# A change to a kernel

A Trainium2 kernel in raw Bass. Each change is traced through the code before it is run; then its result is given, and at the end why.

## The inputs

From the reference program:

~~~python
D_MODEL = 1024
BATCH = 1
SEQ = 2048
DEPTH = 1
MLA_HEADS = 4
QK_NOPE_DIM = 128
QK_ROPE_DIM = 64
QK_DIM = QK_NOPE_DIM + QK_ROPE_DIM
V_HEAD_DIM = 128
Q_LORA_RANK = 512
KV_LORA_RANK = 256
MLA_WIDTH = MLA_HEADS * V_HEAD_DIM
ROPE_THETA = 10000.0
Q_BLOCK = 128
POOL_WINDOWS = (2, 4, 8, 16)
POOL_GROUPS = len(POOL_WINDOWS)
POOL_WIDTH = D_MODEL - MLA_WIDTH
POOL_GROUP_DIM = POOL_WIDTH // POOL_GROUPS
MIX_WIDTH = MLA_WIDTH + POOL_WIDTH
IN_SPLITS = (Q_LORA_RANK, KV_LORA_RANK, QK_ROPE_DIM, MLA_WIDTH, POOL_WIDTH, POOL_WIDTH)
IN_WIDTH = sum(IN_SPLITS)
RMS_EPS = 1e-6
LN_EPS = 1e-5
N_META = 16
MIX_WIDTH_2 = D_MODEL
ATTN_WIDTH = MIX_WIDTH_2 // 2
HGRN_WIDTH = MIX_WIDTH_2 - ATTN_WIDTH
ATTN_HEADS = 8
ATTN_HEAD_DIM = ATTN_WIDTH // ATTN_HEADS
KV_RANK = 128
IDX_HEADS = 4
IDX_DIM = 64
TOPK_MAX = 256
HGRN_EXPAND = 128
HGRN_HEADS = HGRN_WIDTH // HGRN_EXPAND
HGRN_CHUNK = 64
REL_BUCKETS = 32
REL_MAX_DIST = 128
DN_ALPHA = (2 * DEPTH) ** 0.25
EPS = 1e-6
def setup_inputs(seed=0):
    out = dict(first_inputs(seed))
    for name, value in second_inputs(seed + 1).items():
        if name != "x":
            out[name + "_2"] = value
    return out
def setup_inputs(seed=0):
    import zlib
    import numpy as np
    out = dict(_drawn_inputs(seed))
    spreads = {}
    factors = {'q_norm_g': 8.0,
     'w_uq': 3.011,
     'kv_norm_g': 8.0,
     'pool_scale': 3.042,
     'ln_b': 2.718,
     'meta_tokens_2': 7.056,
     'rel_bias_2': 8.0,
     'kv_norm_g_2': 8.0,
     'hgrn_norm_g_2': 2.89,
     'ln_b_2': 2.676}
    for name, (base, spread) in spreads.items():
        noise = np.random.default_rng([zlib.crc32(name.encode()), seed]).standard_normal(out[name].shape)
        drawn = base * np.exp(spread * noise) if base else spread * noise
        out[name] = __import__('jax').numpy.asarray(drawn.astype(out[name].dtype))
    for name, factor in factors.items():
        out[name] = (out[name] * factor).astype(out[name].dtype)
    return out
~~~

## The kernel

This version passes the check below. Parts that the changes do not touch are left out, as marked.

~~~python
import concourse.bass as bass
import numpy as np
from concourse import mybir
from contextlib import ExitStack
D = 1024
S = 2048
P = 128
KC = D // P
TB = 512
G = S // TB
NB = S // P
BG = TB // P
H1 = 4
QR, KVR = 512, 256
ROPE = 64
QK_DIM = 192
RMS_EPS, LN_EPS = 1e-6, 1e-5
ALPHA = 2.0 ** 0.25
POOL_W = (2, 4, 8, 16)
HALO = 16
META = 16
H2, DH2 = 8, 64
HI = 4
TOPK = 256
H3 = 4
LEVELS = (64, 32, 16, 8, 4, 2, 1)
NEAR = 2 * P
# ... lines 28 to 30 left out
RING = 6
SLOTS = 4
# ... lines 33 to 53 left out
QUAD = 32
PARTS = P // QUAD
# ... lines 56 to 71 left out
    for st in mla_steps(g):
# ... lines 73 to 79 left out
def query_tiles(g):
# ... lines 81 to 90 left out
    yield from [("u", g, j) for j in range(4)]
    yield from [("q_nope", g, h) for h in range(H1)]
# ... lines 93 to 100 stand in the diff
META_TILES = ([("t5_row",), ("m_c",), ("m_c_sq",), ("m_v",), ("m_kh",), ("1mean", G - 1)] + [("m_f", h) for h in range(H3)] + [("1var", G - 1)]
# ... lines 102 to 140 left out
    st, after = plain[n], plain[n + 1]
# ... lines 142 to 149 left out
    for n, st in enumerate(plain):
# ... lines 151 to 167 left out
    kind, g = step[0], step[1]
# ... lines 169 to 180 left out
    if kind in ("2square", "2scale", "2store", "begun", "range", "bracket", "round", "ranked", "h_inverse"):
# ... lines 182 to 195 left out
def prob_tiles(i):
    return -(-(i + 1) // BG)
# ... lines 198 to 210 left out
PAIRS = H2 // 2
# ... lines 212 to 249 left out
    for st in attention_steps(g):
# ... lines 251 to 283 left out
        for step in second_steps(g):
# ... lines 285 to 287 left out
    return tiles
# ... lines 289 to 294 stand in the diff
        return ("w_in_kv", name[2])
    if kind == "krope":
        return ("w_in_kv", 2)
    if kind in ("xq", "gate_a", "u", "gate_b"):
# ... lines 299 to 308 stand in the diff
        return ("w_in2", SECOND_CHUNKS["c"])
    if kind == "m_f":
        return ("w_in2", SECOND_CHUNKS["f"] + name[1])
# ... lines 312 to 319 stand in the diff
            out.append((("w_uv",) + name[1:2], "w_uv", 0, name if name[0] == "m_v" else ("v2", name[1], BG - 1)))
# ... lines 321 to 325 left out
def program(nc, A, out_t):
    f32, bf16, i32 = mybir.dt.float32, mybir.dt.bfloat16, mybir.dt.int32
    ALU, ACT, AX = mybir.AluOpType, mybir.ActivationFunctionType, mybir.AxisListType
    u8, u16 = mybir.dt.uint8, mybir.dt.uint16
# ... lines 330 to 337 stand in the diff
            return ctx.enter_context(nc.semaphore(name))
        def alloc(stack, name, shape, dt=f32):
            return stack.enter_context(nc.sbuf_tensor(name, shape, dt))
        ring = [alloc(ctx, f"weights{i}", [P, KC * P]) for i in range(SLOTS)]
# ... lines 342 to 344 left out
        eps = alloc(ctx, "eps", [P, 2])
        even_odd = [alloc(ctx, f"group_{n}", [P, KC, TB]) for n in ("even", "odd")]
        y_all = alloc(ctx, "y_all", [P, KC, TB])
# ... lines 348 to 355 stand in the diff
        one = ExitStack()
# ... lines 357 to 359 left out
        q_nope = alloc(one, "q_nope", [P, H1, TB])
        q_rope = alloc(one, "q_rope", [P, H1, TB // 2])
        lat = alloc(one, "lat", [P, 4, TB])
        turns = alloc(one, "turns", [P, 2, TB])
# ... lines 364 to 371 left out
        mask = alloc(one, "mask", [P, 2, S], bf16)
# ... lines 373 to 385 left out
        bias = alloc(two, "bias", [P, H2, NEAR])
        state = alloc(two, "state", [P, H3, P])
        index = alloc(two, "index", [P, 2 * S])
        sel = alloc(two, "sel", [P, 2, S], bf16)
# ... lines 390 to 419 left out
        INDEX_END = 2 * S - 5 * P
        c_g = index[:, INDEX_END:INDEX_END + TB]
# ... lines 422 to 426 left out
        def probs_of(g, u, e):
            n = keys_of(BG * g + u // PAIRS)
            if g == 0:
                at = (u % 4) * 1024 + e * TB
                return index[:, at:at + n]
            if g == 1:
                y_flat = y_all[:, 0:4, :].rearrange("p k t -> p (k t)")
                of, at = ((index, S), (y_flat, 0) if u < PAIRS else (probs, S), (probs, 0))[u % 3]
# ... lines 435 to 442 left out
        def x_of(g):
# ... lines 444 to 449 stand in the diff
            return y_of(g)[:, 2:4, :]
        def near_of(g):
            return x_of(g)[:, 0:4, :].rearrange("p k t -> p (k t)").rearrange("p (h n) -> p h n", h=H2)
        def index_of(i):
            g, b = i // BG, i % BG
            n = keys_of(i)
            at = keys_of(i - 1) if b % 2 else 0
# ... lines 457 to 468 left out
        banks = [ctx.enter_context(nc.psum_tensor(f"bank{i}", [P, TB], f32)) for i in range(RING)]
        o_acc = [ctx.enter_context(nc.psum_tensor(f"o_acc{i}", [P, TB], f32)) for i in range(2)]
        tile_ready = sem("tile_ready")
        drained = [sem(f"drained{i}") for i in range(RING)]
        w_here = [sem(f"w_here{i}") for i in range(SLOTS)]
# ... lines 474 to 483 left out
        k_normed = sem("k_normed")
        q_normed = sem("q_normed")
# ... lines 486 to 494 left out
        y1_made = sem("y1_made")
        centred = sem("centred")
        squared = sem("squared")
        scaled = sem("scaled")
# ... lines 499 to 503 left out
        std_read = sem("std_read")
        c_normed = sem("c_normed")
# ... lines 506 to 513 left out
        h_free = sem("h_free")
# ... lines 515 to 527 left out
        row_max2 = sem("row_max2")
# ... lines 529 to 534 left out
        y2_made = sem("y2_made")
# ... lines 536 to 539 left out
        tail_centred = sem("tail_centred")
        tail_scaled = sem("tail_scaled")
        sum_step = sem("sum_step")
        ln_summed = sem("ln_summed")
# ... lines 544 to 549 stand in the diff
            def step(eng, ins):
                count[0] += 1
                ins.then_inc(semaphore, 1)
                eng.wait_ge(semaphore, count[0])
            return step
        def wait_x(eng, g, before):
            eng.wait_ge(x_here[g % 2], 32 * (before + 1 - (g % 2 == 0)))
# ... lines 557 to 568 stand in the diff
        def unit_no(g, u):
            return len(mla_units(0)) * g + u
        def by_quarter(ap):
# ... lines 572 to 603 stand in the diff
                wait_tile(eng, "2var", g - 1)
            else:
                wait_tile(eng, "1var", G - 1)
# ... lines 607 to 620 left out
        def _(sp):
# ... lines 622 to 630 left out
            sent = 0
            for name, arr, idx, _ in STREAM:
# ... lines 633 to 636 left out
                if name[0] == "xq" and name[2] == 0:
                    if name[1] == 0:
                        wait_tile(sp, "krope", G - 2)
                        load_x(0, A["x_t"])
                if name[0] == "1out" and name[2] == 0 and name[1] + 1 < G:
                    if name[1] == 0:
                        wait_tile(sp, "krope", G - 1)
# ... lines 644 to 651 stand in the diff
                    sp.wait_ge(stored, 16 * (G - 1))
                    load_x(0, x1_t)
                if name[0] == "2out" and name[2] == 0:
                    if name[1] + 1 < G:
                        if name[1] == 0:
                            sp.wait_ge(stored, 16 * G)
# ... lines 658 to 663 left out
                if name[0] == "f" and name[2] == 2 and name[1] + 1 < G:
                    of = slice(name[1] * TB, (name[1] + 1) * TB)
                    wait_drained(sp, "ki", name[1])
                    sp.dma_start(ki_rows[:, of], ki[:, of]).then_inc(ki_stored, 16)
                if name[0] == "2out" and name[2] == 4 and name[1] + 1 < G:
                    sp.wait_ge(ki_stored, 16 * (name[1] + 1))
                    sp.wait_ge(y2_made, BG * (name[1] + 1))
                    sp.dma_start(ki[:, 0:(name[1] + 1) * TB], ki_rows[:, 0:(name[1] + 1) * TB]).then_inc(ki_loaded, 16)
                if sent == SLOTS:
                    for dst, const in first_constants:
# ... lines 674 to 681 stand in the diff
                    sp.dma_start(vec[:], A["vec"]).then_inc(vec_here, 16)
            for c in range(KC):
                sp.wait_ge(x_out, 2 * G + c)
                sp.dma_start(out_t[:, c, (G - 1) * TB:], x_of(G - 1)[:, c, :]).then_inc(stored2, 16)
            sp.wait_ge(stored2, 16 * (G - 1 + KC))
        def wait_mid(eng, g, r, half):
# ... lines 688 to 700 left out
        def _(pool):
            step = counter(pool_step)
            sum_of = counter(sum_step)
# ... lines 704 to 712 stand in the diff
                ins.then_inc(ln_summed, 1)
# ... lines 714 to 736 left out
            def halve_half(g, r, half):
                bs = halves_of(g)[half]
                of = slice(bs[0], bs[-1] + 1)
                seen, part, taken, base = counts[:, of, r], brk[:, 2, of], brk[:, 3, of], brk[:, 4, of]
# ... lines 741 to 749 left out
                halve_of(pool, pool.tensor_tensor(taken, taken, steps_[:, of, r], ALU.mult))
                pool.tensor_tensor(mids[:, of, r + 1], taken, base, ALU.add).then_inc(half_mid_made[half], 1)
# ... lines 752 to 762 stand in the diff
                sum_query_squares(g)
                if g > 0:
                    sum_squares("1", g - 1, sq_view(probs))
                for j in range(4):
                    wait_drained(pool, "u", g, j)
                    step(pool, pool.tensor_copy(u_in[:, j, 0:HALO], halo[:, j, :]))
                    src = u_in[:, j, :]
                    for s in range(j + 1):
# ... lines 771 to 777 left out
                        src = dst
                    ins.then_inc(win_summed, 1)
# ... lines 780 to 785 stand in the diff
            sum_squares("1", G - 1, y_all)
            for g in range(G):
# ... lines 788 to 806 left out
                for b in range(BG):
# ... lines 808 to 811 left out
                    for h in range(H2):
                        if b > 0:
# ... lines 814 to 819 stand in the diff
            step = counter(act_step)
# ... lines 821 to 825 left out
            def latents(tag, g, features, sq, gain, before, at=0):
                for j in features:
# ... lines 828 to 836 left out
                    elif j == 0 and before is not None:
                        wait_tile(act, *before)
                    drains(A_(lat[:, at + j, :], bank(tag, g, j)[:], ACT.Copy, scale=vec[:, gain + j:gain + j + 1]), tag, g, j)
            def root(name, width, e, free=None):
# ... lines 841 to 847 stand in the diff
                def kv_latents(a, features):
                    latents("kv", a, features, prob_t, VEC["kv_g"], ("v", a - 2, BG - 1) if a > 1 else None, 2 * (a % 2))
                if g == 0:
# ... lines 851 to 857 stand in the diff
                    latents("xq", 0, range(1), y_of(0), VEC["q_g"], None)
# ... lines 859 to 865 left out
            def gain_and_store(tag, g, dst, signal):
                gain, shift = (VEC["ln_g"], VEC["ln_b"]) if tag == "1" else (VEC["ln_g2"], VEC["ln_b2"])
                act.wait_ge(scaled, g + 1 + (0 if tag == "1" else G))
                for c in range(KC):
                    ins = A_(x_of(g)[:, c, :], x_of(g)[:, c, :], ACT.Identity, scale=vec[:, gain + c:gain + c + 1],
                             bias=vec[:, shift + c:shift + c + 1])
# ... lines 872 to 876 left out
            for g in range(G):
# ... lines 878 to 884 left out
                for j in range(4):
                    wait_tile(act, "gate_a", g, j)
                    drains(A_(gate[:, j, :], bank("gate_a", g, j)[:], ACT.Silu), "gate_a", g, j)
                if g > 0:
                    gain_and_store("1", g - 1, x1_t, stored)
                for j in range(4):
                    wait_tile(act, "u", g, j)
                    drains(A_(u_in[:, j, HALO:], bank("u", g, j)[:], ACT.Copy), "u", g, j)
                for h in range(H1):
                    wait_tile(act, "q_nope", g, h)
                    drains(A_(q_nope[:, h, :], bank("q_nope", g, h)[:], ACT.Copy), "q_nope", g, h)
                for j in range(4):
                    wait_tile(act, "gate_b", g, j)
                    drains(A_(y_of(g)[:, 4 + j, :], bank("gate_b", g, j)[:], ACT.Silu), "gate_b", g, j)
# ... lines 899 to 942 left out
                    wait_tile(act, "index", i, c, h)
# ... lines 944 to 971 left out
            for g in range(G):
                he = he_of(g)
                for st in second_steps(g):
# ... lines 975 to 1017 left out
                    elif kind == "c":
                        wait_tile(act, *st)
                        step(act, A_(o_sb[:], bank(*st)[:], ACT.Square))
                        drains(A_(c_g, bank(*st)[:], ACT.Copy, scale=vec[:, VEC["kv_g2"]:VEC["kv_g2"] + 1]), *st)
# ... lines 1022 to 1028 stand in the diff
                    elif kind == "qa":
                        wait_tile(act, *st)
                        drains(A_(qa[:, st[2], :], bank(*st)[:], ACT.Copy, scale=DH2 ** -0.5), *st)
# ... lines 1032 to 1074 left out
                        wait_tile(act, "p2_t", i, 2 * p + e, c)
# ... lines 1076 to 1109 left out
        def _(dve):
# ... lines 1111 to 1156 left out
            def wide(ap, n):
                return ap.unsqueeze(1).broadcast_to([P, n, TB])
# ... lines 1159 to 1164 left out
                step(dve, V.tensor_reduce(same[:, c * QUAD:(c + 1) * QUAD], ident[:].rearrange("p (c n) -> p n c", n=QUAD), AX.X, ALU.add))
# ... lines 1166 to 1174 stand in the diff
                    wait_tile(dve, "k_nope", g, h)
# ... lines 1176 to 1180 left out
            def bias_of(n):
                scale = -QK_DIM ** -0.5
# ... lines 1183 to 1188 left out
                for c in range(PARTS):
                    at = 16 + PARTS * (n % 2)
                    V.tensor_tensor(stat[c * QUAD:(c + 1) * QUAD, at:at + PARTS], both[0:QUAD, :], third[0:QUAD, :],
                                    ALU.min).then_inc(row_max, 1)
            for g in range(G):
                rope_args(G + g, g)
                if g > 0:
# ... lines 1196 to 1203 stand in the diff
                    rotate("q_rope", g, pair)
# ... lines 1205 to 1213 left out
                for j, w in enumerate(POOL_W):
                    dve.wait_ge(win_summed, 4 * g + j + 1)
                    src, u = u_sum[:, j % 2, HALO:], u_in[:, j, HALO:]
# ... lines 1217 to 1220 left out
                for j in range(4):
                    wait_tile(dve, "mix", g, j)
                    wait_drained(dve, "gate_b", g, j)
                    ps = VEC["pool_scale"] + j
                    drains(V.scalar_tensor_tensor(out=y_of(g)[:, 4 + j, :], in0=bank("mix", g, j)[:], scalar=vec[:, ps:ps + 1],
                                                  in1=y_of(g)[:, 4 + j, :], op0=ALU.mult, op1=ALU.mult), "mix", g, j)
                units = mla_units(g)
                dve.wait_ge(pool_step, POOL_STEPS * (g + 1))
                if g == 0:
                    for r in range(PARTS):
                        mask_of(0, r)
                for st in mla_steps(g):
                    kind = st[0]
# ... lines 1234 to 1266 left out
                    elif kind == "blend":
                        i = st[1]
                        at = (i % BG) * P
                        wait_tile(dve, "share1_t", i)
                        share = o_sb[:].rearrange("p (h t) -> p h t", h=H1)
                        drains(V.tensor_tensor(share, bank("share1_t", i)[:].rearrange("p (h t) -> p h t", h=H1),
                                               gate[:, :, at:at + P], ALU.mult), "share1_t", i)
                        wait_drained(dve, "share1_t", i)
# ... lines 1275 to 1280 stand in the diff
            wait_tile(dve, "t5_row")
            step(dve, V.tensor_copy(stat[0:H2, 40:41], bank("t5_row")[0:H2, 0:1]))
            drains(V.tensor_scalar(t5_row, bank("t5_row")[0:H2, 0:3 * P], stat[0:H2, 40:41], None, ALU.subtract), "t5_row")
# ... lines 1284 to 1471 left out
            for g in range(G):
                he, ha, near = he_of(g), ha_of(g), near_of(g)
                for st in second_steps(g):
# ... lines 1475 to 1483 left out
                    elif kind == "begun":
# ... lines 1485 to 1489 left out
                            wait_drained(dve, "hq", g, 2 * pair + e)
# ... lines 1491 to 1499 stand in the diff
                            step(dve, V.tensor_copy(ki[e * DH2:(e + 1) * DH2, g * TB:(g + 1) * TB], bank(*st)[0:DH2, :]))
# ... lines 1501 to 1574 left out
                for st in attention_steps(g):
# ... lines 1576 to 1597 left out
                            wait_tile(dve, "p2_t", before, 2 * q + 1, prob_tiles(before) - 1)
# ... lines 1599 to 1603 left out
                            wait_tile(dve, "s2", i, h, c)
                            if c == len(chunks):
                                dve.wait_ge(near_made, H2 * i + h + 1)
                            drains(V.tensor_tensor_reduce(out=probs_of(g, u, e)[:, at:at + wide_], in0=bank("s2", i, h, c)[:, 0:wide_],
                                                          in1=add, scale=1.0, scalar=-HUGE, op0=ALU.add, op1=ALU.max,
                                                          accum_out=mx[:, h, 1 + c:2 + c]), "s2", i, h, c)
# ... lines 1610 to 1638 left out
                    elif kind == "blend":
# ... lines 1640 to 1644 left out
                        drains(V.tensor_tensor(share, bank("share_t", i)[:].rearrange("p (j t) -> p j t", j=PAIRS),
                                               gate[:, :, b * P:(b + 1) * P], ALU.mult), "share_t", i)
                        wait_drained(dve, "share_t", i)
# ... lines 1648 to 1667 stand in the diff
            done = [0]
# ... lines 1669 to 1693 stand in the diff
                    ins = M(bank(*name)[part, :], ring[n % SLOTS][:, k * P + part.start:k * P + part.stop], rhs[:, k, :],
                            start=(k < 2), stop=(k >= chunks - 2))
                ins.then_inc(tile_ready, 1)
# ... lines 1697 to 1744 left out
            for g in range(G):
# ... lines 1746 to 1780 left out
                for st in mla_steps(g):
# ... lines 1782 to 1815 left out
                    elif kind == "share":
# ... lines 1817 to 1819 left out
                        M(bank("share1_t", i)[:], ones[:], spread_1.rearrange("p n q -> p (n q)"), start=True, stop=True)\
# ... lines 1821 to 1834 stand in the diff
                claim(*name)
                for k in range(KC):
                    ins = M(bank(*name)[:, 0:META], w[:, k * P:(k + 1) * P], x_meta[:, k, :], start=(k == 0), stop=(k == KC - 1))
                ins.then_inc(tile_ready, 1)
# ... lines 1839 to 1892 left out
            for g in range(G):
# ... lines 1894 to 1999 left out
                for st in attention_steps(g):
# ... lines 2001 to 2038 left out
                            ins = nc.tensor.transpose(bank("p2_t", i, h, c)[:, (k % BG) * P:(k % BG + 1) * P],
                                                      probs_of(g, u, e)[:, k * P:(k + 1) * P], ident[:])
# ... lines 2041 to 2070 left out
                    elif kind == "shares":
                        i = st[1]
                        pe.wait_ge(shares_made, i + 1)
                        claim("share_t", i)
# ... lines 2075 to 2084 stand in the diff
def tiled(w, cols):
# ... lines 2086 to 2104 left out
    for pair in range(2):
# ... lines 2106 to 2134 left out
        "w_out2": np.stack([tiled(np.asarray(inp["w_out_2"])[0], c * P + ar(P)) for c in range(KC)]),
# ... lines 2136 to 2153 left out
        "w_out": np.stack([tiled(np.asarray(inp["w_out"]), c * P + ar(P)) for c in range(KC)]),
# ... lines 2155 to 2168 left out
~~~

## The check

Each version is built for the chip and then run in the instruction-level simulator with its race detector on. The run must end, and the outputs must be finite and agree with the reference within bounds. A version can fail by a data race, a semaphore race, a deadlock, NaN or inf, wrong values, a read of memory that it has not written, or a refusal by the build. The simulator fills memory that was never written with NaN and refuses most reads of bytes that still belong to an earlier tile.

## Change 1, to the kernel above

~~~diff
--- before.py
+++ after.py
@@ -93,8 +93,24 @@
     yield from [("q_rope", g, pair) for pair in range(2)]
     yield from [("gate_b", g, j) for j in range(4)]
     yield from [("mix", g, j) for j in range(4)]
+OPENED_BY = {1: 1, 2: 1, 5: 5, 3: 5, 6: 6, 7: 6, 4: 6}
+T_SUMS = {5: 0, 6: 1, 7: 2, 4: 3}
+HALF = TB // 2
+EARLY, LATE = slice(0, HALF), slice(HALF, TB)
+OUT_PAIRS = KC // 2
+def product_order(pairs):
+    out = [(0, 1)]
+    for n in range(pairs):
+        out += [(n, 6), (n, 5), (n, 7)]
+        out += [(n + 1, 1), (n, 4), (n, 2), (n, 3)] if n + 1 < pairs else [(n, 2), (n, 4), (n, 3)]
+    return out
+SUM_PAIRS = [(arr, 2 * n, 2 * n + 1) for arr in ("w_out", "w_out2") for n in range(OUT_PAIRS)]
+def weights_of_product(arr, n, m):
+    if m in T_SUMS:
+        return "sums", SUM_PAIRS.index((arr, 2 * n, 2 * n + 1)), T_SUMS[m]
+    return arr, 2 * n + (m == 3), 1 if m == 1 else 0
 def out_tiles(g, tag):
-    yield from [(tag + "out", g, c) for c in range(KC)]
+    yield from [(tag + "out", g, n, m) for n, m in product_order(OUT_PAIRS)]
     if g == G - 1 and tag == "2":
         yield (tag + "mean", g)
         yield (tag + "var", g)
@@ -289,6 +305,20 @@
 TILES = schedule()
 T = {name: n for n, name in enumerate(TILES)}
 assert len(T) == len(TILES)
+def is_product(name):
+    return name[0] in ("1out", "2out")
+def banks_of_tiles():
+    bank, turn, used, opened = {}, {}, [0] * RING, 0
+    for name in TILES:
+        if is_product(name) and OPENED_BY[name[-1]] != name[-1]:
+            bank[name] = bank[(*name[:-1], OPENED_BY[name[-1]])]
+        else:
+            bank[name] = opened % RING
+            opened += 1
+        turn[name] = used[bank[name]]
+        used[bank[name]] += 1
+    return bank, turn
+BANK, TURN = banks_of_tiles()
 def weight_of(name):
     kind = name[0]
     if kind == "kv":
@@ -299,10 +329,6 @@
         return ("w_in_q", 4 * ("xq", "gate_a", "u", "gate_b").index(kind) + name[2])
     if kind in ("q_nope", "q_rope"):
         return ("w_uq", 4 * (kind == "q_rope") + name[2])
-    if kind == "1out":
-        return ("w_out", name[2])
-    if kind == "2out":
-        return ("w_out2", name[2])
     if kind in SECOND_CHUNKS:
         return ("w_in2", SECOND_CHUNKS[kind] + (name[2] if len(name) > 2 else 0))
     if kind == "m_c":
@@ -312,8 +338,15 @@
     return None
 SECOND_CHUNKS = {"c": 0, "ki": 1, "qi": 2, "qa": 4, "gate2": 8, "hq": 12, "f": 16, "gate_h": 20}
 def stream_of(tiles):
-    out = []
+    out, products = [], []
     for name in tiles:
+        if is_product(name):
+            products.append((name, weights_of_product("w_out" if name[0] == "1out" else "w_out2", *name[2:])))
+            if len(products) == 2:
+                number = product_order(OUT_PAIRS).index(name[2:]) // 2
+                out.append(((*name[:2], number), None, [source for _, source in products], name))
+                products = []
+            continue
         if weight_of(name):
             out.append((name, *weight_of(name), name))
         if name[0] == "m_v" or (name[0] == "v2" and name[2] == 0):
@@ -330,8 +363,12 @@
     x1_t = nc.dram_tensor("x1_t", (P, KC, S), f32, kind="Internal").ap()
     ki_rows = nc.dram_tensor("ki_rows", (P, S), f32, kind="Internal").ap()
     t5_rows = nc.dram_tensor("t5_rows", (H2, 3 * P), f32, kind="Internal").ap()
+    w_sums = nc.dram_tensor("w_sums", (len(SUM_PAIRS), P, 4 * TB), f32, kind="Internal").ap()
     STREAM = stream_of(TILES)
     WSLOT = {name: n for n, (name, _, _, _) in enumerate(STREAM)}
+    W_COUNT = []
+    for n, (_, arr, _, _) in enumerate(STREAM):
+        W_COUNT.append((W_COUNT[n - SLOTS] if n >= SLOTS else 0) + (16 if arr else 32))
     ctx = ExitStack()
     with ctx:
         def sem(name):
@@ -348,8 +385,8 @@
         probs = alloc(ctx, "probs", [P, 2 * S])
         prob_t = alloc(ctx, "prob_t", [P, PT_SLOTS, TB])
         gate = alloc(ctx, "gate", [P, 4, TB])
-        std = alloc(ctx, "std", [P, TB])
-        rstd = alloc(ctx, "rstd", [P, TB])
+        roots = alloc(ctx, "roots", [P, 2, TB])
+        std, rstd = roots[:, 0, :], roots[:, 1, :]
         tmp = alloc(ctx, "tmp", [P, 2, TB])
         o_sb = alloc(ctx, "o_sb", [P, TB])
         stat = alloc(ctx, "stat", [P, 64])
@@ -444,6 +481,26 @@
             return even_odd[g % 2]
         def y_of(g):
             return y_all
+        def halves4(ap):
+            return ap.rearrange("p (k t) -> p k t", k=4)
+        staged_pair = [y_all[:, 4 * n:4 * n + 4, :].rearrange("p k t -> p (k t)") for n in range(2)]
+        pair_sums = [q_nope[:, :, :].rearrange("p h t -> p (h t)"), mask[:, :, :].bitcast(f32).rearrange("p a n -> p (a n)")]
+        def sums_of(tag, g):
+            s3 = halves4(roots[:, :, :].rearrange("p a t -> p (a t)"))
+            if tag == "1":
+                s1, s2 = tmp[:, :, :].rearrange("p a t -> p (a t)"), turns[:, :, :].rearrange("p a t -> p (a t)")
+                s4 = gate[:, 0:2, :].rearrange("p a t -> p (a t)")
+            elif g == 0:
+                s1, s2, s4 = probs[:, 0:1024], probs[:, 1024:2048], probs[:, 2048:3072]
+            elif g == 1:
+                s1, s2, s4 = index[:, 0:1024], index[:, 1024:2048], probs[:, 2048:3072]
+            else:
+                s1, s2, s4 = sel[:, 0, :].bitcast(f32), index[:, 0:1024], probs[:, 2048:3072]
+            return halves4(s1), halves4(s2), s3, halves4(s4)
+        def features_of_product(tag, g, m):
+            y = y_of(g)
+            s1, s2, s3, s4 = sums_of(tag, g)
+            return {1: y[:, 4:8, LATE], 2: y[:, 0:4, LATE], 3: s4, 4: y[:, 0:4, EARLY], 5: s1, 6: s2, 7: s3}[m]
         def he_of(g):
             return y_of(g)[:, 0:2, :], kh[:, g, 0:2, :]
         def ha_of(g):
@@ -544,6 +601,13 @@
         q_sq_made = sem("q_sq_made")
         q_summed = sem("q_summed")
         stored2 = sem("stored2")
+        pair_staged = [sem(f"pair_staged{i}") for i in range(2)]
+        pair_step = sem("pair_step")
+        pair_summed = sem("pair_summed")
+        pair_stored = [sem(f"pair_stored{i}") for i in range(2)]
+        y_summed = sem("y_summed")
+        y_summed_late = sem("y_summed_late")
+        res_step = sem("res_step")
         block = ctx.enter_context(nc.Block())
         def counter(semaphore):
             count = [0]
@@ -557,12 +621,14 @@
         def wait_tile(eng, *name):
             eng.wait_ge(tile_ready, T[name] + 1)
         def wait_drained(eng, *name):
-            n = T[name]
-            eng.wait_ge(drained[n % RING], n // RING + 1)
+            eng.wait_ge(drained[BANK[name]], TURN[name] + 1)
+        def wait_out(eng, tag, g, c):
+            for m in (7, 3) if c % 2 else (2, 4):
+                wait_drained(eng, tag + "out", g, c // 2, m)
         def bank(*name):
-            return banks[T[name] % RING]
+            return banks[BANK[name]]
         def drains(ins, *name):
-            ins.then_inc(drained[T[name] % RING], 1)
+            ins.then_inc(drained[BANK[name]], 1)
         def sq_view(buf):
             return buf[:].rearrange("p (k t) -> p k t", k=KC)
         POOL_STEPS = 4 + (0 + 1 + 2 + 3) + 4
@@ -572,32 +638,52 @@
             return ap.rearrange("p (k c n) -> p c k n", c=PARTS, n=QUAD)
         def residual(tag, g, dve, V):
             x_t = x_of(g)
-            for c in range(KC):
-                wait_tile(dve, tag + "out", g, c)
-                drains(V.scalar_tensor_tensor(out=x_t[:, c, :], in0=x_t[:, c, :], scalar=ALPHA,
-                                              in1=bank(tag + "out", g, c)[:], op0=ALU.mult, op1=ALU.add), tag + "out", g, c)
+            before = OUT_PAIRS * (g + (0 if tag == "1" else G))
+            for n, m in product_order(OUT_PAIRS):
+                name = (tag + "out", g, n, m)
+                wait_tile(dve, *name)
+                got, c, d = bank(*name)[:, 0:HALF], x_t[:, 2 * n, :], x_t[:, 2 * n + 1, :]
+                if m == 1:
+                    d2 = d.rearrange("p (a t) -> p a t", a=2)
+                    V.scalar_tensor_tensor(out=d2, in0=d2, scalar=ALPHA, in1=got.unsqueeze(1).broadcast_to([P, 2, HALF]),
+                                           op0=ALU.mult, op1=ALU.add).then_inc(res_step, 1)
+                    drains(V.scalar_tensor_tensor(out=c[:, EARLY], in0=c[:, EARLY], scalar=ALPHA, in1=got, op0=ALU.mult, op1=ALU.add), *name)
+                elif m == 2:
+                    drains(V.scalar_tensor_tensor(out=c[:, LATE], in0=c[:, LATE], scalar=ALPHA, in1=got, op0=ALU.mult, op1=ALU.add), *name)
+                else:
+                    if m in (6, 5):
+                        dve.wait_ge(res_step, before + n + 1)
+                    else:
+                        wait_drained(dve, *name[:-1], {4: 1, 7: 5, 3: 6}[m])
+                    to = d[:, LATE] if m in (6, 3) else d[:, EARLY] if m in (5, 7) else c[:, EARLY]
+                    drains(V.tensor_tensor(to, to, got, ALU.add), *name)
+        def late_sum(tag, g, dve, V):
+            _, s2, _, s4 = sums_of(tag, g)
+            dve.wait_ge(y_summed, 3 * (g + (0 if tag == "1" else G)) + 3)
+            dve.wait_ge(*((y1_made, BG * (g + 1)) if tag == "1" else (y2_made, BG * (g + 1))))
+            V.tensor_tensor(s4, y_of(g)[:, 0:4, LATE], s2, ALU.subtract).then_inc(y_summed_late, 1)
         def centre(tag, g, dve, V):
             x_t = x_of(g)
             wait_tile(dve, tag + "mean", g)
-            drains(V.tensor_scalar(rstd[:], bank(tag + "mean", g)[:], -1.0 / D, None, ALU.mult), tag + "mean", g)
+            drains(V.tensor_scalar(rstd, bank(tag + "mean", g)[:], -1.0 / D, None, ALU.mult), tag + "mean", g)
             wait_drained(dve, tag + "mean", g)
-            V.tensor_tensor(x_t[:], x_t[:], rstd[:].unsqueeze(1).broadcast_to([P, KC, TB]), ALU.add).then_inc(centred, 1)
+            V.tensor_tensor(x_t[:], x_t[:], rstd.unsqueeze(1).broadcast_to([P, KC, TB]), ALU.add).then_inc(centred, 1)
         def normalise(tag, g, dve, step, V):
             x_t = x_of(g)
             wait_drained(dve, tag + "var", g)
             dve.wait_ge(centred, g + 1 + (0 if tag == "1" else G))
             if tag == "1":
-                step(dve, V.reciprocal(rstd[:], std[:]))
+                step(dve, V.reciprocal(rstd, std))
             else:
-                V.reciprocal(rstd[:], std[:]).then_inc(std_read, 1)
+                V.reciprocal(rstd, std).then_inc(std_read, 1)
                 dve.wait_ge(std_read, N_STD[g] + 1)
-            V.tensor_tensor(x_t[:], x_t[:], rstd[:].unsqueeze(1).broadcast_to([P, KC, TB]), ALU.mult).then_inc(scaled, 1)
+            V.tensor_tensor(x_t[:], x_t[:], rstd.unsqueeze(1).broadcast_to([P, KC, TB]), ALU.mult).then_inc(scaled, 1)
         SECOND_CONSTANTS = ((rel, A["rel"]), (t5_hot, A["t5_hot"]), (anti, A["anti"]), (x_meta[:], A["meta_t"]),
                             (causal[:], A["causal"]), (mask_i, A["lev_mask"]), (halves[:], A["halves"]),
                             (v_meta[:], A["block_diag"]))
         N_CONST2 = 16 * len(SECOND_CONSTANTS)
         def second_begins(eng):
-            wait_tile(eng, "1out", G - 1, 0)
+            wait_tile(eng, "1out", G - 1, 0, 1)
             eng.wait_ge(const2_here, N_CONST2)
         def wait_y_free(eng, g):
             if g > 0:
@@ -644,8 +730,11 @@
                     else:
                         sp.wait_ge(stored, 16 * name[1])
                     load_x(name[1] + 1, A["x_t"])
+                if name == ("1out", 0, 0):
+                    for n in range(2):
+                        sp.wait_ge(pair_stored[n], 8 * len(SUM_PAIRS))
                 if name == ("1out", G - 1, SLOTS):
-                    wait_tile(sp, "1out", G - 1, 0)
+                    wait_tile(sp, "1out", G - 1, 0, 1)
                     for dst, src in SECOND_CONSTANTS:
                         sp.dma_start(dst, src).then_inc(const2_here, 16)
                 if name == ("w_i", (), 0):
@@ -674,8 +763,13 @@
                         sp.dma_start(dst, const).then_inc(const_here, 16)
                 if sent >= SLOTS:
                     wait_tile(sp, *STREAM[sent - SLOTS][3])
-                src = A[arr][idx]
-                sp.dma_start(ring[sent % SLOTS][:, 0:src.shape[1]], src).then_inc(w_here[sent % SLOTS], 16)
+                if arr is None:
+                    for half, (of, n, part) in enumerate(idx):
+                        src = (w_sums if of == "sums" else A[of])[n][:, part * TB:(part + 1) * TB]
+                        sp.dma_start(ring[sent % SLOTS][:, half * TB:(half + 1) * TB], src).then_inc(w_here[sent % SLOTS], 16)
+                else:
+                    src = A[arr][idx]
+                    sp.dma_start(ring[sent % SLOTS][:, 0:src.shape[1]], src).then_inc(w_here[sent % SLOTS], 16)
                 sent += 1
                 if sent == 1:
                     load_x(0, A["x_t"], first=True)
@@ -704,9 +798,9 @@
             halve_of = counter(halve_step)
             def sum_features(tag, g):
                 total, x_t = probs[:, 0:TB], x_of(g)
-                wait_drained(pool, tag + "out", g, 0)
+                wait_out(pool, tag, g, 0)
                 for c in range(1, KC):
-                    wait_drained(pool, tag + "out", g, c)
+                    wait_out(pool, tag, g, c)
                     ins = pool.tensor_tensor(total, x_t[:, 0, :] if c == 1 else total, x_t[:, c, :], ALU.add)
                     if c < KC - 1:
                         sum_of(pool, ins)
@@ -752,11 +846,43 @@
                 pool.wait_ge(half_mid_made[half], pool_halvings(g, r + 1))
                 if r + 2 < ROUNDS:
                     halve_of(pool, pool.tensor_tensor(base, mids[:, of, r + 1], steps_[:, of, r + 2], ALU.subtract))
+            pair_of = counter(pair_step)
+            def sum_weights():
+                for n in range(len(SUM_PAIRS)):
+                    pool.wait_ge(pair_staged[n % 2], 32 * (n // 2 + 1))
+                    if n >= 2:
+                        pool.wait_ge(pair_stored[n % 2], 16 * (n // 2))
+                    c, d = staged_pair[n % 2][:, 0:2 * TB], staged_pair[n % 2][:, 2 * TB:4 * TB]
+                    c1, c2, d1, d2 = c[:, TB:2 * TB], c[:, 0:TB], d[:, TB:2 * TB], d[:, 0:TB]
+                    t1, t2, t3, t4 = (pair_sums[n % 2][:, k * TB:(k + 1) * TB] for k in range(4))
+                    pair_of(pool, pool.tensor_tensor(t1, d1, c1, ALU.subtract))
+                    pair_of(pool, pool.tensor_tensor(t2, d2, t1, ALU.subtract))
+                    pair_of(pool, pool.tensor_tensor(t3, d2, d1, ALU.subtract))
+                    pool.tensor_tensor(t4, c2, t2, ALU.subtract).then_inc(pair_summed, 1)
+            y_sum_of = counter(y_summed)
+            def sum_y(tag, g):
+                y = y_of(g)
+                s1, s2, s3, _ = sums_of(tag, g)
+                if tag == "1":
+                    for j in range(4):
+                        wait_drained(pool, "mix", g, j)
+                else:
+                    pool.wait_ge(h_free, H3 * (g + 1))
+                y_sum_of(pool, pool.tensor_tensor(s3, y[:, 4:8, LATE], y[:, 4:8, EARLY], ALU.subtract))
+                pool.wait_ge(y1_made if tag == "1" else y2_made, BG * g + 2)
+                if tag == "2" and g > 1:
+                    pool.wait_ge(row_max2, H2 * (BG * g + 3))
+                y_sum_of(pool, pool.tensor_tensor(s1, y[:, 4:8, EARLY], y[:, 0:4, EARLY], ALU.add))
+                if tag == "2" and g > 1:
+                    i = BG * g + BG - 1
+                    wait_tile(pool, "p2_t", i, H2 - 3, prob_tiles(i) - 1)
+                y_sum_of(pool, pool.tensor_tensor(s2, s1, y[:, 4:8, LATE], ALU.subtract))
             pool.memset(ones[:], 1.0).then_inc(const_made, 1)
             pool.memset(eps[:, 0:1], RMS_EPS).then_inc(const_made, 1)
             pool.memset(eps[:, 1:2], LN_EPS).then_inc(const_made, 1)
             pool.memset(halo[:], 0.0).then_inc(const_made, 1)
             pool.wait_ge(const_made, 4)
+            sum_weights()
             for g in range(G):
                 if g > 0:
                     sum_features("1", g - 1)
@@ -780,6 +906,7 @@
                 for j in range(4):
                     ins = pool.tensor_copy(halo[:, j, :], u_in[:, j, TB:TB + HALO])
                     step(pool, ins)
+                sum_y("1", g)
             pool.wait_ge(win_summed, 4 * G)
             sum_features("1", G - 1)
             second_begins(pool)
@@ -814,6 +941,7 @@
                             pool.wait_ge(row_max2, H2 * (i - 1) + h + 1)
                         pool.tensor_tensor(near[:, h, NEAR - wn:], bias[:, h, NEAR - wn:], sel[:, i % 2, n - wn:n],
                                            ALU.add).then_inc(near_made, 1)
+                sum_y("2", g)
             sum_features("2", G - 1)
         @block.scalar
         def _(act):
@@ -841,7 +969,16 @@
                 wait_tile(act, *name)
                 if free is not None:
                     act.wait_ge(*free)
-                drains(A_(std[:], bank(*name)[:], ACT.Sqrt, scale=1.0 / width, bias=eps[:, e:e + 1]), *name)
+                drains(A_(std, bank(*name)[:], ACT.Sqrt, scale=1.0 / width, bias=eps[:, e:e + 1]), *name)
+            def stage_pair(n):
+                arr, c, d = SUM_PAIRS[n]
+                for half, f in enumerate((c, d)):
+                    act.dma_start(staged_pair[n % 2][:, half * 2 * TB:(half + 1) * 2 * TB], A[arr][f]).then_inc(pair_staged[n % 2], 16)
+            def store_pair(n):
+                act.wait_ge(pair_summed, n + 1)
+                act.dma_start(w_sums[n], pair_sums[n % 2]).then_inc(pair_stored[n % 2], 16)
+                if n + 2 < len(SUM_PAIRS):
+                    stage_pair(n + 2)
             act.wait_ge(vec_here, 16)
             act.wait_ge(const_made, 4)
             for g in range(G):
@@ -851,7 +988,14 @@
                     kv_latents(0, range(1))
                 kv_latents(g, range(1, 2))
                 root(("kv_sq", g), KVR, 0, (k_normed, g) if g else None)
+                if g == 0:
+                    stage_pair(0)
+                    stage_pair(1)
                 rope_tables(g)
+                if g > 0:
+                    for n in range(4 * g - 4, 4 * g):
+                        if n < len(SUM_PAIRS):
+                            store_pair(n)
                 if g + 1 < G:
                     kv_latents(g + 1, range(1))
                 else:
@@ -1022,7 +1166,7 @@
                     elif kind == "c_sq":
                         wait_tile(act, *st)
                         act.wait_ge(std_read, C_STD[g])
-                        drains(A_(std[:], bank(*st)[:], ACT.Sqrt, scale=1.0 / P, bias=eps[:, 0:1]), *st)
+                        drains(A_(std, bank(*st)[:], ACT.Sqrt, scale=1.0 / P, bias=eps[:, 0:1]), *st)
                     elif kind == "v2":
                         wait_tile(act, *st)
                         drains(A_(v2[:, BG * g + st[2], :], bank(*st)[:], ACT.Copy), *st)
@@ -1166,9 +1310,9 @@
             for g in range(G):
                 rope_args(g, g)
                 wait_drained(dve, "kv_sq", g)
-                step(dve, V.reciprocal(rstd[:], std[:]))
+                step(dve, V.reciprocal(rstd, std))
                 kv_lat = lat[:, 2 * (g % 2):2 * (g % 2) + 2, :]
-                V.tensor_tensor(kv_lat, kv_lat, wide(rstd[:], 2), ALU.mult).then_inc(k_normed, 1)
+                V.tensor_tensor(kv_lat, kv_lat, wide(rstd, 2), ALU.mult).then_inc(k_normed, 1)
                 dve.wait_ge(rope_made, g + 1)
                 rotate_keys(g)
                 for h in range(H1):
@@ -1196,8 +1340,8 @@
                     centre("1", g - 1, dve, V)
                 dve.wait_ge(rope_made, G + g + 1)
                 wait_drained(dve, "q_sq", g)
-                step(dve, V.reciprocal(rstd[:], std[:]))
-                V.tensor_tensor(lat[:], lat[:], wide(rstd[:], 4), ALU.mult).then_inc(q_normed, 1)
+                step(dve, V.reciprocal(rstd, std))
+                V.tensor_tensor(lat[:], lat[:], wide(rstd, 4), ALU.mult).then_inc(q_normed, 1)
                 if g > 0:
                     normalise("1", g - 1, dve, step, V)
                 for pair in range(2):
@@ -1275,6 +1419,7 @@
                         dve.wait_ge(pv_done, H1 * (i + 1))
                         V.tensor_tensor(y_of(g)[:, 0:H1, at:at + P], o_acc[i % 2][:].rearrange("p (h t) -> p h t", h=H1), share,
                                         ALU.mult).then_inc(y1_made, 1)
+                late_sum("1", g, dve, V)
                 residual("1", g, dve, V)
             second_begins(dve)
             step(dve, V.tensor_copy(lev_mask[:].rearrange("p l t -> p (l t)"), mask_i))
@@ -1491,9 +1636,9 @@
                         decayed(g, pair, 0)
                     elif kind == "c_sq":
                         wait_drained(dve, *st)
-                        V.reciprocal(rstd[:], std[:]).then_inc(std_read, 1)
+                        V.reciprocal(rstd, std).then_inc(std_read, 1)
                         dve.wait_ge(std_read, C_STD[g] + 1)
-                        V.tensor_tensor(c_g, c_g, rstd[:], ALU.mult).then_inc(c_normed, 1)
+                        V.tensor_tensor(c_g, c_g, rstd, ALU.mult).then_inc(c_normed, 1)
                     elif kind == "ki":
                         wait_tile(dve, *st)
                         for e in range(2):
@@ -1648,20 +1793,21 @@
                         dve.wait_ge(pvm_done, i + 1)
                         V.tensor_tensor(y_of(g)[:, 0:4, b * P:(b + 1) * P], o_acc[i % 2][:].rearrange("p (j t) -> p j t", j=PAIRS),
                                         share, ALU.mult).then_inc(y2_made, 1)
+                late_sum("2", g, dve, V)
                 wait_x(dve, g, G + 2 * (g // 2) + 1)
                 residual("2", g, dve, V)
             x_t = x_of(G - 1)
             wait_tile(dve, "2mean", G - 1)
-            drains(V.tensor_scalar(rstd[:], bank("2mean", G - 1)[:], -1.0 / D, None, ALU.mult), "2mean", G - 1)
+            drains(V.tensor_scalar(rstd, bank("2mean", G - 1)[:], -1.0 / D, None, ALU.mult), "2mean", G - 1)
             wait_drained(dve, "2mean", G - 1)
             for c in range(KC):
-                V.tensor_tensor(x_t[:, c, :], x_t[:, c, :], rstd[:], ALU.add).then_inc(tail_centred, 1)
+                V.tensor_tensor(x_t[:, c, :], x_t[:, c, :], rstd, ALU.add).then_inc(tail_centred, 1)
             wait_drained(dve, "2var", G - 1)
             dve.wait_ge(tail_centred, KC)
-            V.reciprocal(rstd[:], std[:]).then_inc(std_read, 1)
+            V.reciprocal(rstd, std).then_inc(std_read, 1)
             dve.wait_ge(std_read, N_STD[G - 1] + 1)
             for c in range(KC):
-                V.tensor_tensor(x_t[:, c, :], x_t[:, c, :], rstd[:], ALU.mult).then_inc(tail_scaled, 1)
+                V.tensor_tensor(x_t[:, c, :], x_t[:, c, :], rstd, ALU.mult).then_inc(tail_scaled, 1)
         @block.tensor
         def _(pe):
             M = nc.tensor.matmul
@@ -1669,25 +1815,43 @@
             def claim(*name):
                 assert T[name] == done[0]
                 done[0] += 1
-                n = T[name]
-                if n >= RING:
-                    pe.wait_ge(drained[n % RING], n // RING)
-            def project(name, rhs, chunks, heads_made=None, parts=False):
+                if TURN[name] > 0:
+                    pe.wait_ge(drained[BANK[name]], TURN[name])
+            def project(name, rhs, chunks, parts=False):
                 n = WSLOT[name]
-                pe.wait_ge(w_here[n % SLOTS], 16 * (n // SLOTS + 1))
+                pe.wait_ge(w_here[n % SLOTS], W_COUNT[n])
                 claim(*name)
-                order = list(range(chunks)) if heads_made is None else [4, 5, 6, 7, 0, 1, 2, 3]
-                for at, k in enumerate(order):
+                for k in range(chunks):
                     if parts and k % 2 == 0:
                         pe.wait_ge(x_part[k // 2], 16)
-                    if heads_made is not None and k == 0:
-                        pe.wait_ge(y1_made, heads_made)
                     ins = M(bank(*name)[:], ring[n % SLOTS][:, k * P:(k + 1) * P], rhs[:, k, :],
-                            start=(at == 0), stop=(at == chunks - 1))
+                            start=(k == 0), stop=(k == chunks - 1))
                 ins.then_inc(tile_ready, 1)
+            def project_out(tag, g):
+                stage = g + (0 if tag == "1" else G)
+                made = y1_made if tag == "1" else y2_made
+                for at, (pair, m) in enumerate(product_order(OUT_PAIRS)):
+                    n = WSLOT[(tag + "out", g, at // 2)]
+                    if at % 2 == 0:
+                        pe.wait_ge(w_here[n % SLOTS], W_COUNT[n])
+                    if pair == 0 and m in (6, 5, 7):
+                        pe.wait_ge(y_summed, 3 * stage + {7: 1, 5: 2, 6: 3}[m])
+                    elif pair == 0 and m == 4:
+                        pe.wait_ge(made, BG * g + 2)
+                    elif pair == 0 and m == 2:
+                        pe.wait_ge(made, BG * (g + 1))
+                    elif pair == 0 and m == 3:
+                        pe.wait_ge(y_summed_late, stage + 1)
+                    name = (tag + "out", g, pair, m)
+                    claim(*name)
+                    of = features_of_product(tag, g, m)
+                    for k in range(4):
+                        ins = M(bank(*name)[:, 0:HALF], ring[n % SLOTS][:, at % 2 * TB + k * P:at % 2 * TB + (k + 1) * P], of[:, k, :],
+                                start=(OPENED_BY[m] == m and k == 0), stop=(k == 3), skip_group_check=True)
+                    ins.then_inc(tile_ready, 1)
             def project_halves(name, rhs, chunks):
                 n = WSLOT[name]
-                pe.wait_ge(w_here[n % SLOTS], 16 * (n // SLOTS + 1))
+                pe.wait_ge(w_here[n % SLOTS], W_COUNT[n])
                 claim(*name)
                 for k in range(chunks):
                     part = slice((k % 2) * ROPE, (k % 2 + 1) * ROPE)
@@ -1821,14 +1985,13 @@
                             .then_inc(tile_ready, 1)
                 for j in range(4):
                     wait_drained(pe, "mix", g, j)
-                for c in range(KC):
-                    project(("1out", g, c), y_of(g), KC, BG * (g + 1) if c == 0 else None)
+                project_out("1", g)
             second_begins(pe)
             claim("t5_row")
             M(bank("t5_row")[0:H2, 0:3 * P], rel, t5_hot, start=True, stop=True).then_inc(tile_ready, 1)
             def weights(key):
                 n = WSLOT[key]
-                pe.wait_ge(w_here[n % SLOTS], 16 * (n // SLOTS + 1))
+                pe.wait_ge(w_here[n % SLOTS], W_COUNT[n])
                 return ring[n % SLOTS]
             def meta_features(name):
                 w = weights(name)
@@ -2075,10 +2238,8 @@
                         for p in range(PAIRS):
                             ins = nc.tensor.transpose(bank("share_t", i)[:, p * P:(p + 1) * P], tmp[:, 0, p * P:(p + 1) * P], ident[:])
                         ins.then_inc(tile_ready, 1)
-                pe.wait_ge(y2_made, BG * (g + 1))
                 pe.wait_ge(h_free, H3 * (g + 1))
-                for c in range(KC):
-                    project(("2out", g, c), y_of(g), KC)
+                project_out("2", g)
             mean_of("2", G - 1)
             variance_of("2", G - 1, y_of(G - 1))
             assert done[0] == len(TILES)
~~~

### Trace

1. The diff, in order.
 - Tile lists: each output projection becomes 4 pairs × 7 products; `product_order`, `OPENED_BY` and `BANK`/`TURN` replace `T % RING`.
 - `stream_of`: two products share one ring slot; two DMAs per slot, counted by `W_COUNT`. New DRAM `w_sums`.
 - `std`/`rstd` become views of `roots`. New views: `staged_pair` (y_all), `pair_sums` (q_nope, mask), `sums_of` (tmp, turns, roots, gate, and later probs, index, sel).
 - New semaphores: `pair_staged`, `pair_step`, `pair_summed`, `pair_stored`, `y_summed`, `y_summed_late`, `res_step`.
 - DVE: new `residual` and `late_sum`. SP: `pair_stored` waits and split loads.
 - Pool: `sum_weights`, `sum_y`, `wait_out`. ACT: `stage_pair`, `store_pair`.
 - PE: `project_out`, `claim` by `TURN`; the `heads_made` argument goes, and so does the `y2_made` wait before "2out".

2. Is the algebra right? Let c1, d1 be weight columns 512:1024 and c2, d2 columns 0:512. Then t1=d1−c1, t2=d2−t1, t3=d2−d1, t4=c2−t2. With Y the features, s1=Y48E+Y04E, s2=s1−Y48L, s3=Y48L−Y48E, s4=Y04L−s2. P1=Y48L·c1, P2=Y04L·c2, P3=s4·d2, P4=Y04E·t4, P5=s1·t1, P6=s2·t2, P7=s3·t3. Winograd's form gives c late = P1+P2, d late = P1+P6+P5+P3, d early = P1+P6+P7+P5, c early = P1+P6+P7+P4, where t4 already has its sign turned. `T_SUMS` selects t1..t4 as columns 0..3 and `weights_of_product` takes d2 for m=3. The values agree.

3. Do the banks carry those sums? Bank of 1 holds P1 then P1+P2; bank of 5 holds P5 then P5+P3; bank of 6 holds P6, P6+P7, P6+P7+P4. DVE adds m=6 to d late, m=5 to d early, m=7 (P6+P7) to d early, m=3 (P5+P3) to d late, m=4 to c early. All four totals match step 2. `start` is set only for the opener's k=0. The Trainium skill's PSUM page says a matmul without `first_mm` adds where the bit is set, and that a synchronised read of a partial sum is allowed.

4. Can a bank be reopened under an open sum? Openers run 1₀, 6₀, 5₀, 1₁, 6₁, 5₁, 1₂. Bank of 1₀ is reopened six openers later, while 2₀ and 3₀ come before 6₁. A follower such as 7₀ claims with TURN one above 6₀, so PE waits until DVE has drained 6₀. No overlap of PE and DVE follows.

5. DVE hazards in `residual`: m=6 and 5 wait `res_step` ≥ before+n+1; m=7 waits for 5's drain, 3 for 6's, 4 for 1's. Every read-modify-write has its wait. `wait_out` waits for 7 and 3 (d) or 2 and 4 (c), the final writers. Closed.

6. Stream counts: 28 products make 14 entries, numbers 0..13, each adding 32 to its slot; `W_COUNT[n]` accumulates 16 or 32 for that slot. The tests on `name[2] == 0`, `== 4` and `SLOTS` still meet entries. At "2out" number 4, four entries have been sent and `y2_made` needs none of the later ones, so no cycle appears.

7. Weight sums, SBUF side. Stage 0 and 1 go out in the key loop at g=0. At g=1 ACT stores n=0..3, at g=2 n=4..7; each store waits `pair_summed` n+1 and, while n+2 is below 8, restages n+2. Pool waits `pair_staged` ≥ 32·(n//2+1), full counts. Restaging y_all follows pool's last read. ACT's later `latents("xq", 0, range(1), y_of(0), ...)` at key g=3 comes after ACT has waited for `pair_summed` 8, so y_all is free of pool by then.

8. Who releases `pair_sums`? Pool rewrites a buffer only after `pool.wait_ge(pair_stored[n % 2], 16 * (n // 2))`. The last such waits are n=6 and n=7, value 48: they prove stores 4 and 5. Stores 6 (from q_nope) and 7 (from mask) raise each semaphore to 64. The one line that waits for 64 is SP's `pair_stored[n], 8 * len(SUM_PAIRS)` at ("1out", 0, 0).

9. Does that SP wait come before the next write of q_nope? The next writer is ACT at g=0: `wait_tile(act, "q_nope", g, h)` then `A_(q_nope[:, h, :], ...)`. In the stream, q_nope, q_rope and gate_b entries precede ("1out", 0, 0), and SP reaches it after sending them; PE's q_nope tiles need only their own entries. So ACT may write q_nope without SP having passed the wait.

10. Is there another route? ACT issued store 6 itself, but `dma_start` only starts a transfer: the Trainium skill's DMA page makes the full completion semaphore the ordering an author has. ACT waits on no `pair_stored`. Unprinted lines are unchanged by the diff, and `pair_stored` is a new name, so they cannot wait on it. Pool goes on to `sum_query_squares(0)` with only 48 proved. The DMA's read of q_nope and ACT's write are therefore unordered.

11. The same holds for mask: `mask_of(0, r)` on DVE follows `dve.wait_ge(pool_step, POOL_STEPS * (g + 1))`. Pool's steps prove store 5, not store 7, whose read of mask is unordered with that write. In practice the stores would land long before, but no semaphore says so.

12. A second weak place: SP loads `SECOND_CONSTANTS` after tile ("1out", G−1, 0, 1). That tile formerly came after `y1_made` 16; now it reads only y[4:8, LATE], while `turns` (in stack `one`) holds s2 until product 6 of pair 3. The `two` destinations' addresses are left out, so an overlap is not decided.

13. Other sums. roots (s3) is rewritten for the next group by `centre` (`rstd`), which waits for the mean tile after all products, and by ACT's `root` (`std`), which waits for its own tile, also after them; gate (s4) is written by DVE after `y1_made` 4(g+1). These close. SBUF grows by nothing; operands for pool are all SBUF.

14. Forecast: arithmetic, banks and counts hold. The last two stores to `w_sums` read q_nope and mask with no order against the writes that follow in the first query group, on every schedule. A race report is expected there first.

Verdict before the run: it fails with a data race (chance of passing: 15 in 100).

### Result

The version failed with a data race.

~~~text
RaceCondition: Single-core race (core 0)
WRITE(q_nope) without proper synchronization with prior op READ(q_nope) that updates pair_stored0 to 64, but this WRITE only waited on pair_stored0 >= 48. The prior op is SDMA packets on HWDGE queue of Activation (qActDynamicHW) engines 0,1,2,3,4,5,6,7,8,9,10,11,12,13,14,15 (#22 on engine 0).
Prior Instruction I-3486 : ACT DMACopy wait:S[pair_summed]>=7 out=[dt.float32@w_sums_set+1572864:[[2048, 128], [1, 2048]]] in=[dt.float32@q_nope_set:[[2048, 128], [1, 2048]]] queue=qActDynamicHW mode=Copy oob_is_err=True cce_op=AluOpType.bypass single_packet=False ant_dge_precooked=True  update:S[pair_stored0]+=16
Current Instruction I-3563 : ACT Activation wait:S[tile_ready]>=62 out=[dt.float32@q_nope_set:[[2048, 128], [1, 512]]] in=[dt.float32@bank1_set:[[512, 128], [1, 512]], 0, 1, 0] func=ActivationFunctionType.Copy  update:S[drained1]++1
~~~

## Trying a fix

Steps 8 to 11 found this: I-3486 is store 6, raising `pair_stored0` to 64; I-3563, the ACT copy into q_nope, has only 48 behind it. ACT needs 64 there, DVE needs `pair_stored1` at 64 before mask. Step 12's early constant load likely shares the slip and is moved.

~~~diff
--- before.py
+++ after.py
@@ -734,6 +734,6 @@
                     for n in range(2):
                         sp.wait_ge(pair_stored[n], 8 * len(SUM_PAIRS))
-                if name == ("1out", G - 1, SLOTS):
-                    wait_tile(sp, "1out", G - 1, 0, 1)
+                if name == ("1out", G - 1, 13):
+                    wait_tile(sp, "1out", G - 1, 3, 2)
                     for dst, src in SECOND_CONSTANTS:
                         sp.dma_start(dst, src).then_inc(const2_here, 16)
@@ -1035,4 +1035,6 @@
                     wait_tile(act, "u", g, j)
                     drains(A_(u_in[:, j, HALO:], bank("u", g, j)[:], ACT.Copy), "u", g, j)
+                if g == 0:
+                    act.wait_ge(pair_stored[0], 8 * len(SUM_PAIRS))
                 for h in range(H1):
                     wait_tile(act, "q_nope", g, h)
@@ -1372,4 +1374,5 @@
                 dve.wait_ge(pool_step, POOL_STEPS * (g + 1))
                 if g == 0:
+                    dve.wait_ge(pair_stored[1], 8 * len(SUM_PAIRS))
                     for r in range(PARTS):
                         mask_of(0, r)
~~~

Four stores per buffer make 64, and ACT issues all eight during the key groups, so both new waits can end. Constants now load before stream entry 13, after product 25, whose weights lie in entry 12; by then PE has finished with tmp, turns and roots, so no cycle is expected. Left-out writers of mask, or overlaps of the second stage's sums in probs, index and sel, could still hide a second race. Chance of passing: 66 in 100.

The patched version failed with a data race.

~~~text
RaceCondition: Single-core race (core 0)
WRITE(probs) without proper synchronization with prior op READ(probs) which is PE instruction #5189, but this WRITE is only synchronized with PE instructions through #5184.
Prior Instruction I-22855 :  PE Matmult wait:S[drained1]>=132 out=[dt.float32@bank1_set:[[512, 128], [1, 256]]] in=[dt.float32@probs_set:[[4096, 128], [1, 256]], dt.float32@weights1_set+512:[[1024, 128], [1, 128]]] start_tensor_calc=True stop_tensor_calc=False tile_size=(128, 128) tile_position=(0, 0) 
Current Instruction I-1574 :  PL TensorTensor wait:S[drained4]>=133 out=[dt.float32@probs_set:[[4096, 128], [1, 512]]] in=[dt.float32@group_even_set:[[4096, 128], [1, 512]], dt.float32@group_even_set+512:[[4096, 128], [1, 512]]] op=AluOpType.add  update:S[sum_step]++1
~~~

### A second try, on top of the first

The first fault is gone and another, which it hid, now shows. I-22855 is a PE matmul reading 256 columns at the start of probs: `s1` of `sums_of("2", 0)`, `probs[:, 0:1024]`, k=0 of a product 5. I-1574 is Pool's first add in `sum_features("2", 0)`: `total` is `probs[:, 0:TB]`, its inputs are two features of group_even. `wait_out` for features 0 and 1 proves only the products up to product 3 of pair 0, while pairs 1 to 3 still read `s1`; PE is known through #5184, the reader is #5189. The change's choice of probs for `s1` set it off. Pool has to wait for the last reader, product 5 of pair 3. Moving `s1` would need free columns that left-out lines may use. For stage 1 and the later groups `s1` and `s2` lie outside probs, and `s4` starts at column 2048.

~~~diff
--- before.py
+++ after.py
@@ -800,4 +800,6 @@
                 total, x_t = probs[:, 0:TB], x_of(g)
                 wait_out(pool, tag, g, 0)
+                if tag == "2" and g == 0:
+                    wait_tile(pool, "2out", g, OUT_PAIRS - 1, 5)
                 for c in range(1, KC):
                     wait_out(pool, tag, g, c)
~~~

PE finishes its matmuls in order, so the tile of product 5 in pair 3 covers every earlier read of `s1`. The products need earlier Pool sums, DVE's `y2_made`, `y_summed_late` and drains, and stream entries, none of which follows this wait, so no cycle is expected. The risk is in groups 1 to 3, whose sums reuse index and sel beside left-out writers, and in the values, which no run has yet compared. Chance of passing: 66 in 100.

The patched version passed the check.

The reported races are cured: the stores' last counts are proved, and Pool's first add follows the last reader of `s1`. No chip run was made. In that one group, Pool's first add no longer overlaps the products up to product 5 of pair 3. The first hunk of the first try, which moves the constant load, adds order that no report called for, a guess at left-out addresses; it and the mask wait were not run alone. "`s4` starts at column 2048" is false for stage 1: there it is `gate[:, 0:2, :]`.

## Why change 1 failed

The rule for the stores is the Trainium skill's, on the DMA page: only the full completion count shows that a transfer has ended. In the kernel before change 1 the printed lines have no DMA reading q_nope or mask, so nothing had to be waited for there.

The second fault has its own rule: a buffer's next writer must be ordered after the last read of it, not after the first results made from it. `sum_features` waits for each feature just before adding it. That protects its inputs, but its output `total` lies where product 5 of all four pairs finds `s1`. From product 3 of pair 0, which `wait_out` proves, to the first matmul of product 5 in pair 1 is five PE instructions. Before the change the projection read only y and the weight ring, so no product read the columns that `total` overwrites.

A chip has no other order for the stores either, so `w_sums` could receive activations. The stores are issued a full key group or more earlier, so whether a run would be harmed is unclear (not run).

The trace in hindsight. The forecast was right. Steps 8 to 10 decided it, and the message bears them out.

Step 13 tests only roots and gate among the sums; those in tmp, probs, index and sel went untested, though `total` in `sum_features` also lies in `probs[:, 0:TB]`. That is where the second race was, in the second stage at g=0. The wait for product 5 of pair 3 removed that report.

Step 11's mask race was never reported by a run; the patched version closes it with DVE's wait. Step 12 rested on left-out addresses. The run of the failing version stopped earlier, and the runs after it already had the constants loaded later, so they do not show whether the first placement overlapped `turns`. The later load waits for product 2 of pair 3, which covers the reads of tmp, turns and roots, but not product 3's read of gate.

To carry over. When a working buffer is lent to a DMA store before its normal use, check that the next write is ordered after the last store's read of it, for instance by a wait for that store's full count on the writer's own engine or through another engine that made that wait: a reuse loop that waits only before each refill does not by its own waits prove the final store on each buffer. When new data is put in an old scratch buffer, check its old writers against the last read of the new data.
